# A change to a kernel

A Trainium2 kernel in Tile. Each change is traced through the code before it is run; then its result is given, and at the end why.

## The inputs

From the reference program:

~~~python
D_MODEL = 1024
BATCH = 1
SEQ = 256
DEPTH = 2
RET_HEAD_DIM = 128
RET_WIDTH = D_MODEL // 2
RET_HEADS = RET_WIDTH // RET_HEAD_DIM
HGRN_HEAD_DIM = 128
HGRN_WIDTH = D_MODEL - RET_WIDTH
HGRN_HEADS = HGRN_WIDTH // HGRN_HEAD_DIM
MIX_WIDTH = RET_WIDTH + HGRN_WIDTH
IN_WIDTHS = [RET_WIDTH] * 4 + [HGRN_WIDTH] * 5
IN_COLS = sum(IN_WIDTHS)
RET_CHUNK = 128
HGRN_CHUNK = 64
ROPE_BASE = 10000.0
N_EXPERTS = 16
CAPACITY_FACTOR = 2
EXPERT_FF = 1024
NORM_EPS = 1e-6
GRID_W = 64
CTX_LEN = 256
N_MIXERS = 2
N_POOL_GROUPS = 4
POOL_WINDOWS = (2, 4, 8, 16)
POOL_GROUP_DIM = D_MODEL // N_POOL_GROUPS
HEAD_DIM = 128
N_Q_HEADS = D_MODEL // HEAD_DIM
N_KV_HEADS = 2
Q_PER_KV = N_Q_HEADS // N_KV_HEADS
QKV_DIM = (N_Q_HEADS + 2 * N_KV_HEADS) * HEAD_DIM
ROPE_THETA = 10000.0
Q_BLOCK = 128
D_FF = 4 * D_MODEL
N_MOD = 6
EPS = 1e-6
N_POOL_LAYERS = (DEPTH + 1) // 2
N_ATTN_LAYERS = DEPTH // 2
_drawn_inputs = setup_inputs
def setup_inputs(seed=0):
    out = dict(first_inputs(seed))
    for name, value in second_inputs(seed + 1).items():
        if name != "x":
            out[name + "_2"] = value
    return out
def setup_inputs(seed=0):
    import zlib
    import numpy as np
    out = dict(_drawn_inputs(seed))
    spreads = {}
    factors = {'ret_norm_g': 3.622,
     'hgrn_norm_g': 3.33,
     'lower_bounds': 7.72,
     'norm2_g': 2.814,
     'final_norm_g': 2.946,
     'g_mix_pre_2': 3.313,
     'g_mlp_post_2': 2.847,
     'g_q_2': 8.0,
     'g_k_2': 8.0,
     'g_mix_post_2': 5.041,
     'pool_scale_2': 2.768}
    for name, (base, spread) in spreads.items():
        noise = np.random.default_rng([zlib.crc32(name.encode()), seed]).standard_normal(out[name].shape)
        drawn = base * np.exp(spread * noise) if base else spread * noise
        out[name] = __import__('jax').numpy.asarray(drawn.astype(out[name].dtype))
    for name, factor in factors.items():
        out[name] = (out[name] * factor).astype(out[name].dtype)
    return out
~~~

## The kernel

This version passes the check below. Parts that the changes do not touch are left out, as marked.

~~~python
from contextlib import ExitStack
import numpy as np
import concourse.bass as bass
import concourse.tile as tile
from concourse import mybir
from concourse.masks import make_identity
from concourse._compat import with_exitstack
F32 = mybir.dt.float32
F32R = mybir.dt.float32r
U8 = mybir.dt.uint8
AF = mybir.ActivationFunctionType
ALU = mybir.AluOpType
AX = mybir.AxisListType
P = 128
T = 256
D = 1024
KT = D // P
DEPTH = 2
HEADS = 4
NE = 16
CAP = 32
EPS = 1e-6
QS = 128 ** -0.5
WINDOWS = (2, 4, 8, 16)
LEVELS = (1, 2, 4, 8, 16, 32)
RING = 15
COLS = {}
_at = 0
for _n, _w in (("norm1", 16), ("norm2", 16), ("final", 8), ("mix_pre", 16), ("mix_post", 16), ("mlp_pre", 16),
               ("mlp_post", 16), ("pool_scale", 8), ("ret", 8), ("hgrn", 8), ("lower", 8), ("b_ada", 96), ("cond", 16)):
    COLS[_n] = (_at, _at + _w)
    _at += _w
NCOLS = _at
def rr(ap):
    return ap.bitcast(F32R)
@with_exitstack
def tile_two_blocks(ctx: ExitStack, tc: tile.TileContext, ap, out, taps=None, stop=None):
    nc = tc.nc
    PE, ACT, DVE, POOL, SP = nc.tensor, nc.scalar, nc.vector, nc.gpsimd, nc.sync
    cst = ctx.enter_context(tc.tile_pool(name="cst", bufs=1))
    ring = ctx.enter_context(tc.tile_pool(name="ring", bufs=RING))
    wsp = ctx.enter_context(tc.tile_pool(name="wsp", bufs=3))
    wk = ctx.enter_context(tc.tile_pool(name="wk", bufs=1))
    sm = ctx.enter_context(tc.tile_pool(name="sm", bufs=2))
    psb = ctx.enter_context(tc.tile_pool(name="psb", bufs=2, space=bass.MemoryType.PSUM))
    psm = ctx.enter_context(tc.tile_pool(name="psm", bufs=4, space=bass.MemoryType.PSUM))
    counter = [0]
    def nm(s):
        counter[0] += 1
        return f"{s}_{counter[0]}"
    def w8(tag):
        return wk.tile([P, 2048], F32, tag=tag, name=nm(tag))
    def w4(tag):
        return wk.tile([P, 1024], F32, tag=tag, name=nm(tag))
    def small(n, tag, dt=F32, parts=P, bufs=2):
        return sm.tile([parts, n], dt, tag=tag, name=nm(tag), bufs=bufs)
    def big():
        return psb.tile([P, 1024], F32, tag="big", name=nm("big"))
    def med():
        return psm.tile([P, 512], F32, tag="med", name=nm("med"))
    def tap(name, t):
        if taps is not None and name in taps:
            SP.dma_start(taps[name], t)
    def slab(src, n=1024, **split):
        t = ring.tile([P, 1024], F32, tag="slab", name=nm("slab"))
        v = t[:, :n]
        if split:
            v = v.rearrange("p (a b) -> p a b", **split)
        SP.dma_start(v, src)
        return t
    def split(t):
        hi = wsp.tile([P, 1024], F32, tag="wh", name=nm("wh"))
        ACT.copy(rr(hi), t)
        lo = wsp.tile([P, 1024], F32, tag="wl", name=nm("wl"))
        DVE.tensor_tensor(rr(lo), t, hi, op=ALU.subtract)
# ... lines 76 to 78 left out
    def split_k1(w, k):
        return split(slab(w[k * P:(k + 1) * P, :]))
    def mm3(ps, a, b, first, last, fresh=True):
# ... lines 82 to 106 left out
    mod = cst.tile([P, DEPTH, 2, 48], F32, name="mod")
    lbc = cst.tile([P, 2, HEADS], F32, name="lbc")
    def col(name, i, n):
        a = COLS[name][0] + i
        return cols[:, a:a + n]
# ... lines 112 to 117 left out
    def rstd_of(src, n, junk):
        ss = small(1, "ss")
        ACT.activation(junk[:, :n], src, AF.Square, accum_out=ss)
        return rsqrt(ss, 1, n)
    def normalize(src, dst, junk):
        for tt in range(2):
            r = rstd_of(src[:, tt, :], D, junk)
            DVE.tensor_scalar(dst[:, tt, :], src[:, tt, :], r, None, op0=ALU.mult)
    def transposed(src, ks, evac):
        ks = list(ks)
        for i in range(0, len(ks), 2):
            ps = med()
            for j, k in enumerate(ks[i:i + 2]):
                for tt in range(2):
                    PE.transpose(ps[:, j * T + tt * P:j * T + (tt + 1) * P], src(tt, k), ident)
            for j, k in enumerate(ks[i:i + 2]):
                evac(k, ps[:, j * T:(j + 1) * T])
# ... lines 135 to 140 left out
    def xT_pair():
        H = wk.tile([P, KT, T], F32, tag="xh", name=nm("xh"))
        L = wk.tile([P, KT, T], F32, tag="xl", name=nm("xl"))
        return H, L
# ... lines 145 to 151 left out
    def rows(c, tag):
        r = w4(tag)
        for half in range(2):
            ps = med()
            for j in range(4):
                k = half * 4 + j
                PE.matmul(ps[:, j * P:(j + 1) * P], c[:, k:k + 1].to_broadcast([P, P]), ident, start=True, stop=True)
            ACT.copy(r[:, half * 512:(half + 1) * 512], ps)
        return r
    def out_linear(acc, w, H, L):
        for kk in range(KT):
            wh, wl = split_k1(w, kk)
            for tt in range(2):
                a = (H[:, kk, tt * P:(tt + 1) * P], L[:, kk, tt * P:(tt + 1) * P])
                for half in range(2):
                    o = half * 512
                    mm3(acc[tt][:, o:o + 512], a, (wh[:, o:o + 512], wl[:, o:o + 512]), kk == 0, kk == KT - 1)
    def lower_bounds():
        a, b = col("lower", 0, 4), col("lower", 4, 4)
        m = small(4, "lbm")
        DVE.tensor_tensor(m, a, b, op=ALU.max)
        e = small(8, "lbe")
        DVE.tensor_tensor(e[:, 0:4], a, m, op=ALU.subtract)
        DVE.tensor_tensor(e[:, 4:8], b, m, op=ALU.subtract)
        ACT.activation(e, e, AF.Exp)
        s = small(4, "lbs")
        DVE.tensor_tensor(s, e[:, 0:4], e[:, 4:8], op=ALU.add)
        DVE.reciprocal(s, s)
        DVE.tensor_tensor(e[:, 0:4], e[:, 0:4], s, op=ALU.mult)
        DVE.tensor_tensor(e[:, 4:8], e[:, 4:8], s, op=ALU.mult)
# ... lines 182 to 188 stand in the diff
        normalize(h, xn.rearrange("p (a d) -> p a d", a=2), junk)
# ... lines 190 to 199 stand in the diff
                    kk = k2 * 2 + k
                    first, last = kk == 0, kk == KT - 1
                    if token:
                        for tt in range(2):
                            a = (xh[:, kk, tt * P:(tt + 1) * P], xl[:, kk, tt * P:(tt + 1) * P])
                            mm3(out_ps[tt], a, (wh[:, k * 512:(k + 1) * 512], wl[:, k * 512:(k + 1) * 512]), first, last)
                    else:
# ... lines 207 to 212 stand in the diff
        q2, kd = QD[:, :1024], QD[:, 1024:]
        ps = chunk(4, False)
        sg = w4("w5")
        for i in range(2):
            sl = slice(i * 512, (i + 1) * 512)
            ACT.activation(sg[:, sl], ps[:, sl], AF.Sigmoid)
            DVE.scalar_tensor_tensor(q2[:, sl], ps[:, sl], QS, sg[:, sl], op0=ALU.mult, op1=ALU.mult)
        for d in range(2):
# ... lines 221 to 223 left out
            for i in range(2):
                sl = slice(i * 512, (i + 1) * 512)
                ACT.activation(f[:, sl], ps[:, sl], AF.Sigmoid)
                ACT.activation(kf[:, sl], ps[:, sl], AF.Sigmoid, scale=-1.0)
            if l > 0:
                for i in range(HEADS):
                    sl = slice(i * T, (i + 1) * T)
                    DVE.tensor_scalar(f[:, sl], f[:, sl], lbc[:, 1, i:i + 1], lbc[:, 0, i:i + 1], op0=ALU.mult, op1=ALU.add)
                    DVE.tensor_scalar(kf[:, sl], kf[:, sl], lbc[:, 1, i:i + 1], None, op0=ALU.mult)
        DVE.tensor_tensor(kd, KKv[:, 0, :], KKv[:, 1, :], op=ALU.add)
        DVE.tensor_tensor(QQv[:, 1, :], q2, FB2[:, :1024], op=ALU.mult)
        DVE.tensor_tensor(QQv[:, 0, :], q2, FB2[:, 1024:], op=ALU.mult)
        def lvl(t, b, start, n):
            base = t[:, start:start + 1]
            p0 = list(list(base.ap)[0])
            return bass.AP(base.tensor, base.offset, [p0, [2 * b, n // (2 * b)], [1024 + b, 2], [1, b]])
        ST = w8("d2").rearrange("p (s h t) -> p s h t", s=2, h=HEADS)
        def scores(lhs, rhs, mask):
            for tt in range(2):
                ps = med()
                for i in range(HEADS):
                    o = i * T + tt * P
                    PE.matmul(ps[:, i * P:(i + 1) * P], lhs[:, o:o + P], rhs(o), start=True, stop=True)
                dst = ST[:, tt, :, tt * P:(tt + 1) * P]
                src = ps.rearrange("p (h t) -> p h t", h=HEADS)
                if mask is None:
                    ACT.copy(dst, src)
                else:
                    DVE.copy_predicated(dst, masks[:, mask, :].unsqueeze(1).to_broadcast([P, HEADS, P]), src)
        tf, tb = FB2[:, :1024], FB2[:, 1024:]
        tot = [w4("t0"), w4("t1")]
        def level_products(b):
            kb = w4("w4")
            ACT.copy(kb.rearrange("p (n c i) -> p n c i", c=2, i=b), lvl(KK, b, 0, 1024))
            return kb
        def double(b, tf, tb, n):
            nb = 1024 // (2 * b)
            QP, QSv = (QQv[:, d, :].rearrange("p (n c i) -> p n c i", c=2, i=b) for d in (1, 0))
            KS, KP = (KKv[:, d, :].rearrange("p (n c i) -> p n c i", c=2, i=b) for d in (0, 1))
            tfv = tf.rearrange("p (n c) -> p n c", c=2)
            tbv = tb.rearrange("p (n c) -> p n c", c=2)
            def upd(x, y):
                DVE.tensor_tensor(x, x, y.to_broadcast([P, nb, b]), op=ALU.mult)
            upd(QP[:, :, 1, :], tfv[:, :, 0:1])
            upd(KS[:, :, 0, :], tfv[:, :, 1:2])
            upd(QSv[:, :, 0, :], tbv[:, :, 1:2])
            upd(KP[:, :, 1, :], tbv[:, :, 0:1])
            o = tot[n % 2]
            nf, nb_ = o[:, :nb], o[:, 512:512 + nb]
            POOL.tensor_tensor(nf, tfv[:, :, 0], tfv[:, :, 1], op=ALU.mult)
# ... lines 274 to 292 stand in the diff
                    o = i * T + tt * P
                    PE.matmul(ps[:, i * P:(i + 1) * P], kb[:, o:o + P], lvl(QQ, b, o, P), start=True, stop=True)
                dst = ST[:, tt, :, tt * P:(tt + 1) * P]
                src = ps.rearrange("p (h t) -> p h t", h=HEADS)
                if n == 0:
                    ACT.copy(dst, src)
                else:
                    DVE.copy_predicated(dst, masks[:, n, :].unsqueeze(1).to_broadcast([P, HEADS, P]), src)
            state = double(b, state[0], state[1], n)
            if n == 0:
                scores(kd, lambda o: q2[:, o:o + P], 0)
        for a, lhs, rhs in ((0, KKv[:, 0, :], QQv[:, 1, :]), (1, KKv[:, 1, :], QQv[:, 0, :])):
            ps = med()
            for i in range(HEADS):
                o, u = i * T + a * P, i * T + (1 - a) * P
                PE.matmul(ps[:, i * P:(i + 1) * P], lhs[:, o:o + P], rhs[:, u:u + P], start=True, stop=True)
            ACT.copy(ST[:, a, :, (1 - a) * P:(2 - a) * P], ps.rearrange("p (h t) -> p h t", h=HEADS))
        def evac2(ps2, dst, silu):
            for tt in range(2):
                sl = slice(tt * 512, (tt + 1) * 512)
                if silu:
                    s = w4("w5")
                    ACT.activation(s[:, :512], ps2[tt], AF.Sigmoid)
                    DVE.tensor_tensor(dst[:, sl], ps2[tt], s[:, :512], op=ALU.mult)
                else:
                    ACT.copy(dst[:, sl], ps2[tt])
        QK = w8("d5")
        for d in range(2):
            ps2 = chunk(d, True)
            for tt in range(2):
                pv = ps2[tt].rearrange("p (h c i) -> p h c i", h=HEADS, c=2)
                t = w4("w5")
                t1 = t[:, :512].rearrange("p (h c i) -> p h c i", h=HEADS, c=2)
                t2 = t[:, 512:].rearrange("p (h c i) -> p h c i", h=HEADS, c=2)
                for c in range(2):
                    cs, sn = (rot[:, tt, x, :].unsqueeze(1).to_broadcast([P, HEADS, 64]) for x in range(2))
# ... lines 329 to 334 left out
        for d in range(2):
            def put(k, ps, d=d):
                ACT.copy(QT[:, d * 1024 + k * T:d * 1024 + (k + 1) * T], ps)
# ... lines 338 to 350 left out
        rgs, hi, hgs = w4("w2"), w4("w1"), w4("w3")
# ... lines 352 to 355 left out
        for tt in range(2):
# ... lines 357 to 363 left out
            ss = small(4, "ss4")
            DVE.tensor_reduce(ss, sq[:, :512].rearrange("p (h d) -> p h d", h=HEADS), axis=AX.X, op=ALU.add)
            r = rsqrt(ss, 4, P)
            o = RH[:, tt * 512:(tt + 1) * 512]
            DVE.tensor_tensor(o.rearrange("p (h d) -> p h d", h=HEADS), ps.rearrange("p (h d) -> p h d", h=HEADS),
                              r.unsqueeze(2).to_broadcast([P, HEADS, P]), op=ALU.mult)
            DVE.tensor_tensor(o, o, rgs[:, tt * 512:(tt + 1) * 512], op=ALU.mult)
        for tt in range(2):
            ps = med()
            for i in range(HEADS):
                for st in range(2):
                    PE.matmul(ps[:, i * P:(i + 1) * P], ST[:, st, i, tt * P:(tt + 1) * P],
                              hi[:, st * 512 + i * P:st * 512 + (i + 1) * P], start=st == 0, stop=st == 1)
            sq = w4("w5")
            r = rstd_of(ps, 512, sq)
            DVE.scalar_tensor_tensor(RH[:, 1024 + tt * 512:1024 + (tt + 1) * 512], ps, r, hgs[:, tt * 512:(tt + 1) * 512],
                                     op0=ALU.mult, op1=ALU.mult)
        mh, ml = xT_pair()
        def gain(k):
            return col("ret", l * 4 + k, 1) if k < 4 else col("hgrn", l * 4 + k - 4, 1)
        def src(tt, k):
            o = (k // 4) * 1024 + tt * 512 + (k % 4) * P
            return RH[:, o:o + P]
        transposed(src, range(KT), to_hl(mh, ml, gain))
        acc = [big(), big()]
        out_linear(acc, w_out, mh, ml)
        for tt in range(2):
# ... lines 391 to 397 stand in the diff
        xT = wk.tile([P, KT, T], F32, tag="xh", name=nm("xh"))
        def put(k, ps):
            ACT.activation(xT[:, k, :], ps, AF.Copy, scale=col("norm2", l * 8 + k, 1))
        transposed(lambda tt, k: xnv[:, tt, k * P:(k + 1) * P], range(KT), put)
        wr = small(KT * NE, "wr", bufs=1).rearrange("p (k e) -> p k e", k=KT)
        POOL.dma_start(wr, ap["w_router"][l].rearrange("(k p) e -> p k e", p=P))
        aff = small(2 * NE, "aff").rearrange("p (a e) -> p a e", a=2)
        lg = med()
        for tt in range(2):
            for k in range(KT):
                PE.matmul(lg[:, tt * NE:(tt + 1) * NE], xT[:, k, tt * P:(tt + 1) * P], wr[:, k, :], start=k == 0, stop=k == KT - 1)
        lgv = lg[:, :2 * NE].rearrange("p (a e) -> p a e", a=2)
        mx = small(2, "mx")
        DVE.tensor_reduce(mx, lgv, axis=AX.X, op=ALU.max)
        DVE.tensor_tensor(aff, lgv, mx.unsqueeze(2).to_broadcast([P, 2, NE]), op=ALU.subtract)
        ACT.activation(aff, aff, AF.Exp)
        se = small(2, "se")
        DVE.tensor_reduce(se, aff, axis=AX.X, op=ALU.add)
        DVE.reciprocal(se, se)
        DVE.tensor_tensor(aff, aff, se.unsqueeze(2).to_broadcast([P, 2, NE]), op=ALU.mult)
        pa = med()
        for tt in range(2):
            PE.transpose(pa[:NE, tt * P:(tt + 1) * P], aff[:, tt, :], ident)
        rt = w4("w3")
        work, chosen, pos = (rt[:NE, i * T:(i + 1) * T] for i in range(3))
        ACT.copy(work, pa[:NE, :T])
        m8 = small(8, "m8", parts=NE)
        for _ in range(CAP // 8):
            DVE.max(m8, work)
            DVE.match_replace(work, m8, work, -1.0)
        DVE.tensor_scalar(chosen, work, 0.0, None, op0=ALU.is_lt)
        DVE.tensor_tensor_scan(pos, chosen, zrow, 0.0, op0=ALU.add, op1=ALU.add)
        DVE.tensor_tensor(pos, pos, chosen, op=ALU.mult)
        pp = med()
        for tt in range(2):
# ... lines 433 to 436 left out
        for tt in range(2):
            o = one[:, tt * 512:(tt + 1) * 512]
            DVE.tensor_tensor(rr(o).rearrange("p (e s) -> p e s", e=NE), iota.unsqueeze(1).to_broadcast([P, NE, CAP]),
                              posT[:, tt * NE:(tt + 1) * NE].unsqueeze(2).to_broadcast([P, NE, CAP]), op=ALU.is_equal)
        xh8, xl8 = w8("d3"), w8("d5")
        ACT.copy(rr(xh8), xn)
        DVE.tensor_tensor(rr(xl8), xn, xh8, op=ALU.subtract)
        xe = [w8("d0"), w8("d1")]
        for k in range(KT):
            ps = med()
            for tt in range(2):
                for i, x in enumerate((xh8, xl8)):
                    o = tt * D + k * P
                    PE.matmul(ps, rr(x[:, o:o + P]), rr(one[:, tt * 512:(tt + 1) * 512]), start=tt == 0 and i == 0, stop=tt == 1 and i == 1)
            dst = xe[k // 4][:, (k % 4) * 512:(k % 4 + 1) * 512]
            g = col("norm2", l * 8 + k, 1)
            if k % 2:
                ACT.activation(dst, ps, AF.Copy, scale=g)
            else:
                DVE.tensor_scalar(dst, ps, g, None, op0=ALU.mult)
        for tt in range(2):
            DVE.tensor_tensor(gat[:, tt * 512:(tt + 1) * 512].rearrange("p (e s) -> p e s", e=NE),
                              one[:, tt * 512:(tt + 1) * 512].rearrange("p (e s) -> p e s", e=NE),
                              aff[:, tt, :].unsqueeze(2).to_broadcast([P, NE, CAP]), op=ALU.mult)
        pg = w4("w2")
        for i in range(2):
            ps = med()
            for j in range(2):
                g = i * 2 + j
# ... lines 466 to 471 stand in the diff
                for half in range(2):
                    for j in range(4):
                        PE.matmul(dst[32 * j:32 * j + 32, half * 512:(half + 1) * 512], act(k, j), sl[j][:, half * 512:(half + 1) * 512],
                                  start=k == 0, stop=k == KT - 1, skip_group_check=True)
        for g in range(4):
            def xe_l(k8, j):
                o = (k8 % 4) * 512 + (4 * g + j) * CAP
# ... lines 479 to 484 stand in the diff
                sl = slice(half * 512, (half + 1) * 512)
# ... lines 486 to 491 stand in the diff
            hT = w4("w5")
            for i in range(2):
                ps = med()
                for j in range(4):
                    o = (i * 4 + j) * P
                    PE.transpose(ps[:, j * P:(j + 1) * P], hid[:, o:o + P], ident)
                ACT.copy(hT[:, i * 512:(i + 1) * 512], ps)
            Y = big()
            expert_mm(Y, ap["w_down"], lambda f, j: hT[:, f * P + j * 32:f * P + (j + 1) * 32], g)
            ye = w4("t0")
            for half in range(2):
                sl = slice(half * 512, (half + 1) * 512)
                ACT.copy(ye[:, sl], Y[:, sl])
                for tt in range(2):
# ... lines 506 to 513 stand in the diff
        cc = col("cond", 0, 16).rearrange("p (k r) -> p k r", r=2)
        sg = small(16, "scs").rearrange("p (k r) -> p k r", r=2)
        ACT.activation(sg, cc, AF.Sigmoid)
        DVE.tensor_tensor(sc[:, :, 0:2], cc, sg, op=ALU.mult)
        for third in range(3):
            ps = med()
            for k in range(KT):
                s = [slab(ap["w_ada"][l, k * P:(k + 1) * P, third * 2048 + i * 1024:third * 2048 + (i + 1) * 1024]) for i in range(2)]
# ... lines 522 to 527 stand in the diff
                PE.transpose(pt[:, i * P:(i + 1) * P], t[:, i * P:(i + 1) * P], ident)
            pv = pt.rearrange("p (i j c) -> p j i c", i=4, j=4)
# ... lines 530 to 535 stand in the diff
        return g
    def gate_rows(l, r, c, post, tag):
# ... lines 538 to 547 stand in the diff
    def add_normed(x, tt, y, grow, junk):
        r = rstd_of(y, D, junk)
        t = junk
        for half in range(2):
# ... lines 552 to 591 stand in the diff
                ps = med()
                for g2 in range(2):
                    g = half * 2 + g2
                    for k in range(2):
                        kk = 2 * g + k
                        a = (dh[:, kk, tt * P:(tt + 1) * P], dl[:, kk, tt * P:(tt + 1) * P])
                        o = (2 * g2 + k) * 256
                        wh, wl = wp[half]
# ... lines 600 to 607 stand in the diff
            wh, wl = split_k2(ap["w_mlp_in"][l], k2, c)
            for k in range(2):
                kk = k2 * 2 + k
                for f in range(4):
                    o = k * 512 + f * P
                    mm3(ph[f // 2][:, (f % 2) * T:(f % 2 + 1) * T], (wh[:, o:o + P], wl[:, o:o + P]), (H[:, kk, :], L[:, kk, :]), kk == 0, kk == KT - 1, f % 2 == 0)
        hh, hl = w4(tg[0]), w4(tg[1])
        for i in range(2):
            sl = slice(i * 512, (i + 1) * 512)
            r, sq = small(512, "relu", bufs=1), small(512, "relu2", bufs=1)
            ACT.activation(r, ph[i], AF.Relu)
            DVE.tensor_tensor(sq, r, r, op=ALU.mult)
            ACT.copy(rr(hh[:, sl]), sq)
            DVE.tensor_tensor(rr(hl[:, sl]), sq, hh[:, sl], op=ALU.subtract)
        return hh, hl
    def mlp_out_mm(ps, hid, w, tt, half, f, first, last):
        hh, hl = hid
        o, u = f * T + tt * P, half * 512
        mm3(ps, (hh[:, o:o + P], hl[:, o:o + P]), (w[0][:, u:u + 512], w[1][:, u:u + 512]), first, last)
    def mlp_lat(l, H, L, tags):
        acc = [big(), big()]
        def out_part(c, hid):
            for f in range(4):
                w = split_k1(ap["w_mlp_out"][l], c * 4 + f)
                for tt in range(2):
                    for half in range(2):
                        mlp_out_mm(acc[tt][:, half * 512:(half + 1) * 512], hid, w, tt, half, f, c == 0 and f == 0, c == 7 and f == 3)
        prev = None
        for c in range(8):
            hid = mlp_in(l, c, H, L, tags[c % 2])
            if prev is not None:
                out_part(c - 1, prev)
            prev = hid
        out_part(7, prev)
        return acc
    ctx_x = ctx_acc = None
    kvc = cst.tile([P, 4, T], F32, name="kvc")
    def qkv_chunk(H, L, c):
        out_ps = [med(), med()]
# ... lines 647 to 663 left out
    def rope(src, nh, tt, dst, junk):
# ... lines 665 to 667 left out
        t1, t2 = view(junk[:, :n]), view(junk[:, 512:512 + n])
        s, d = view(src), view(dst)
        for c in range(2):
            cs, sn = (axial[:, tt, x, :].rearrange("p (a i) -> p a i", a=2).unsqueeze(1).to_broadcast([P, nh, 2, 32]) for x in range(2))
# ... lines 672 to 675 left out
    def ctx_kv(H, L, tg):
        ps2 = qkv_chunk(H, L, 2)
        kn = w4(tg)
        for tt in range(2):
            head_norm(ps2[tt], 2, 1, kn[:, tt * 256:(tt + 1) * 256], kn[:, 512:])
            ACT.copy(kvc[:, 2 + tt, :], ps2[tt][:, 256:])
        def put(k, ps):
            ACT.copy(kvc[:, k, :], ps)
        transposed(lambda tt, k: kn[:, tt * 256 + k * P:tt * 256 + (k + 1) * P], range(2), put)
    def attention(x):
        l = 1
        H, L = modulated(x, l, 0, 0, "mix_pre", w8("d0"), w4("w5"))
# ... lines 688 to 694 left out
        for c in (2, 0, 1):
# ... lines 696 to 699 left out
            for tt in range(2):
                junk = w4("w5")
# ... lines 702 to 706 left out
            def put(k, ps):
                ACT.copy(kTv[:, k, T:] if c == 2 else qTv[:, c * 4 + k, :], ps)
            transposed(lambda tt, k: qn[:, tt * n + k * P:tt * n + (k + 1) * P], range(nh), put)
        oh, ol = xT_pair()
        for i in range(8):
            kv = i // 4
            pT = w8("d2" if i % 2 else "d3").rearrange("p (k t) -> p k t", k=4, t=512)
            pr = w4("w2" if i % 2 else "w3")
            for tt in range(2):
                ps = med()
                PE.matmul(ps, qTv[:, i, tt * P:(tt + 1) * P], kTv[:, kv, :], start=True, stop=True)
                mx = small(2, "amx", bufs=4)
                DVE.tensor_reduce(mx[:, 0:1], ps, axis=AX.X, op=ALU.max)
                DVE.tensor_scalar(mx[:, 1:2], mx[:, 0:1], -QS, None, op0=ALU.mult)
                se = small(2, "ase", bufs=4)
                pv = pr[:, tt * 512:(tt + 1) * 512]
                ACT.activation(pv, ps, AF.Exp, bias=mx[:, 1:2], scale=QS, accum_out=se[:, 0:1])
                DVE.reciprocal(se[:, 1:2], se[:, 0:1])
                DVE.tensor_scalar(pv, pv, se[:, 1:2], None, op0=ALU.mult)
                pt = med()
                for k in range(4):
                    PE.transpose(pt[:, k * P:(k + 1) * P], pv[:, k * P:(k + 1) * P], ident)
                ACT.copy(pT[:, :, tt * P:(tt + 1) * P], pt.rearrange("p (k t) -> p k t", k=4))
            po = med()
            for k in range(4):
                PE.matmul(po[:, :T], Vv[:, k, kv * P:(kv + 1) * P], pT[:, k, :T], start=k == 0, stop=k == 3)
            ACT.copy(rr(oh[:, i, :]), po[:, :T])
            DVE.tensor_tensor(rr(ol[:, i, :]), po[:, :T], oh[:, i, :], op=ALU.subtract)
        grow = gate_rows(l, 0, 2, "mix_post", "w0")
        acc = [big(), big()]
# ... lines 737 to 804 stand in the diff
    c = {}
    half = 64
    inv = (np.float32(10000.0) ** (-np.arange(half, dtype=f) / f(half))).astype(f)
    ang = np.arange(T, dtype=f)[:, None] * inv[None, :]
    c["rot"] = np.stack([np.cos(ang), np.sin(ang)], 1).reshape(2, P, P).transpose(1, 0, 2).reshape(P, 256)
    inv = np.power(f(10000.0), -np.arange(0, half, 2, dtype=f) / f(half)).astype(f)
    t = np.arange(T)
    ang = np.concatenate([(t // 64).astype(f)[:, None] * inv, (t % 64).astype(f)[:, None] * inv], 1)
    c["axial"] = np.stack([np.cos(ang), np.sin(ang)], 1).reshape(2, P, P).transpose(1, 0, 2).reshape(P, 256)
    lg = np.log1p(-(2.0 ** (-5.0 - np.arange(HEADS))))
    dist = np.abs(np.arange(384)[None, :] - 128 - np.arange(P)[:, None])
    c["decay"] = np.concatenate([np.exp(g * dist) * QS for g in lg], 1)
    s = np.arange(P)
    m = [s[:, None] == s[None, :]]
    for b in (2, 4, 8, 16, 32, 64):
        m.append((s[:, None] // (2 * b) == s[None, :] // (2 * b)) & (s[:, None] // b != s[None, :] // b))
    c["masks"] = np.stack(m, 1).reshape(P, 7 * P)
    c["iota"] = np.broadcast_to(np.arange(1, CAP + 1), (P, CAP))
# ... lines 823 to 830 stand in the diff
        return a.reshape(-1, P).T
    n = {"norm1": "norm1_g", "norm2": "norm2_g", "final": "final_norm_g", "mix_pre": "g_mix_pre_2", "mix_post": "g_mix_post_2",
         "mlp_pre": "g_mlp_pre_2", "mlp_post": "g_mlp_post_2", "pool_scale": "pool_scale_2", "ret": "ret_norm_g",
         "hgrn": "hgrn_norm_g", "lower": "lower_bounds", "b_ada": "b_ada_2"}
    i = {k: np.asarray(v) for k, v in i.items()}
    parts = [columns(i[n[k]]) for k in COLS if k != "cond"]
    cond = np.stack([columns(i["c_2"]), columns(i["c_ctx_2"])], 2).reshape(P, 16)
    a = {"cols": np.concatenate(parts + [cond], 1), "x": i["x"][0], "ctx": i["ctx_2"][0], "w_in": i["w_in"], "w_out": i["w_out"],
         "w_router": i["w_router"], "w_gate": i["w_gate"], "w_up": i["w_up"], "w_down": i["w_down"], "w_ada": i["w_ada_2"],
         "w_pool": i["w_pool_2"][0], "w_qkv": i["w_qkv_2"][0], "g_q": i["g_q_2"], "g_k": i["g_k_2"], "w_o": i["w_o_2"][0],
         "w_mlp_in": i["w_mlp_in_2"], "w_mlp_out": i["w_mlp_out_2"]}
    a.update(constants())
    return {k: np.ascontiguousarray(v) for k, v in a.items()}
def kernel(**inputs):
# ... lines 845 to 851 left out
    out = nc.dram_tensor("out_0_dram", (T, D), F32, kind="ExternalOutput").ap()
# ... lines 853 to 855 left out
    return r.results[0]["out_0_dram"].reshape(1, T, D)
~~~

## The check

Each version is built for the chip and then run in the instruction-level simulator with its race detector on. The run must end, and the outputs must be finite and agree with the reference within bounds. A version can fail by a data race, a semaphore race, a deadlock, NaN or inf, wrong values, a read of memory that it has not written, or a refusal by the build. The simulator fills memory that was never written with NaN and refuses most reads of bytes that still belong to an earlier tile. Tile gives a tile its slot at its first write; tiles of one tag take their slots in the order in which the code first writes them, while other ready work may be reordered; a deadlock over slots is found when the kernel is built.

## Change 1, to the kernel above

~~~diff
--- before.py
+++ after.py
@@ -182,7 +182,7 @@
         DVE.tensor_tensor(s, e[:, 0:4], e[:, 4:8], op=ALU.add)
         DVE.tensor_tensor(lbc[:, 0, :], s, e[:, 0:4], op=ALU.subtract)
         DVE.tensor_scalar(lbc[:, 1, :], lbc[:, 0, :], -1.0, 1.0, op0=ALU.mult, op1=ALU.add)
-    def mixer(l):
+    def mixer(l, fill):
         w_in, w_out = ap["w_in"][l], ap["w_out"][l]
         xh, xl = xT_pair()
         xn, junk = w8("d0"), w4("w5")
@@ -190,10 +190,8 @@
         transposed(lambda tt, k: xn[:, tt * D + k * P:tt * D + (k + 1) * P], range(KT),
                    to_hl(xh, xl, lambda k: col("norm1", l * 8 + k, 1)))
         def chunk(c, token):
-            if token:
-                out_ps = [med(), med()]
-            else:
-                out_ps = big()
+            acc = big()
+            out_ps = [acc[:, :512], acc[:, 512:]] if token else acc
             for k2 in range(4):
                 wh, wl = split_k2(w_in, k2, c)
                 for k in range(2):
@@ -207,6 +205,7 @@
                         for i in range(HEADS):
                             o = k * 512 + i * P
                             mm3(out_ps[:, i * T:(i + 1) * T], (wh[:, o:o + P], wl[:, o:o + P]), (xh[:, kk, :], xl[:, kk, :]), first, last, i % 2 == 0)
+            fill()
             return out_ps
         QQ, KK, FB2, QD = w8("d0"), w8("d1"), w8("d3"), w8("d4")
         QQv, KKv = (t.rearrange("p (a x) -> p a x", a=2) for t in (QQ, KK))
@@ -274,19 +273,8 @@
             POOL.tensor_tensor(nb_, tbv[:, :, 0], tbv[:, :, 1], op=ALU.mult)
             return nf, nb_
         state = [tf, tb]
-        first_kb = []
-        def do_level(n, b):
-            kb = level_products(b)
-            mask = None if b == 64 else n + 1
-            scores(kb, lambda o: lvl(QQ, b, o, P), mask)
-        pend = []
         for n, b in enumerate((1, 2, 4, 8, 16, 32, 64)):
             kb = level_products(b)
-            pend.append((n, b, kb))
-            if n == 0:
-                pass
-            lv = pend.pop()
-            ps_l = []
             for tt in range(2):
                 ps = med()
                 for i in range(HEADS):
@@ -391,7 +379,7 @@
             for half in range(2):
                 sl = slice(half * 512, (half + 1) * 512)
                 DVE.tensor_tensor(h[:, tt, sl], h[:, tt, sl], acc[tt][:, sl], op=ALU.add)
-    def moe(l, filler):
+    def moe_route(l):
         xn, junk = w8("d2"), w4("w5")
         xnv = xn.rearrange("p (a d) -> p a d", a=2)
         normalize(h, xnv, junk)
@@ -466,6 +454,8 @@
                 for tt in range(2):
                     PE.transpose(ps[:, j * T + tt * P:j * T + (tt + 1) * P], gat[:, tt * 512 + g * P:tt * 512 + (g + 1) * P], ident)
             ACT.copy(pg[:, i * 512:(i + 1) * 512], ps)
+        return xe, pg
+    def moe_experts(l, xe, pg, filler):
         def expert_mm(dst, w, act, g):
             for k in range(KT):
                 sl = [slab(w[l, 4 * g + j, k * P:(k + 1) * P, :]) for j in range(4)]
@@ -479,6 +469,7 @@
                 return xe[k8 // 4][:, o:o + CAP]
             G, U = big(), big()
             expert_mm(G, ap["w_gate"], xe_l, g)
+            filler(3 * g)
             sg = w4("w3")
             hid = w4("w4")
             for half in range(2):
@@ -486,6 +477,7 @@
                 ACT.activation(sg[:, sl], G[:, sl], AF.Sigmoid)
                 DVE.tensor_tensor(sg[:, sl], G[:, sl], sg[:, sl], op=ALU.mult)
             expert_mm(U, ap["w_up"], xe_l, g)
+            filler(3 * g + 1)
             for half in range(2):
                 sl = slice(half * 512, (half + 1) * 512)
                 DVE.tensor_tensor(hid[:, sl], U[:, sl], sg[:, sl], op=ALU.mult)
@@ -506,8 +498,8 @@
                     ps = med()
                     PE.matmul(ps, pg[:, g * T + tt * P:g * T + (tt + 1) * P], ye[:, sl], start=True, stop=True)
                     DVE.tensor_tensor(h[:, tt, sl], h[:, tt, sl], ps, op=ALU.add)
-            filler(g)
-    def ada(l):
+            filler(3 * g + 2)
+    def ada_steps(l):
         t = w4("t1")
         sc = t[:, 512:768].rearrange("p (k m) -> p k m", k=KT)
         DVE.memset(sc, 0.0)
@@ -522,6 +514,8 @@
                 for j in range(4):
                     PE.matmul(ps[32 * j:32 * j + 32, :], sc[:, k, :], s[j // 2][:, (j % 2) * 512:(j % 2 + 1) * 512],
                               start=k == 0, stop=k == KT - 1, skip_group_check=True)
+                if k < KT - 1:
+                    yield
             ACT.copy(t[:, :512], ps)
             pt = med()
             for i in range(4):
@@ -530,6 +524,7 @@
             b = col("b_ada", l * 48 + third * 16, 16).rearrange("p (j i) -> p j i", j=4)
             for r in range(2):
                 DVE.tensor_tensor(mod[:, l, r, third * 16:(third + 1) * 16].rearrange("p (j i) -> p j i", j=4), pv[:, :, :, r], b, op=ALU.add)
+            yield
     def mod_gain(l, r, c, pre):
         g = small(8, "mg", bufs=4)
         DVE.scalar_tensor_tensor(g, mod[:, l, r, c * 8:(c + 1) * 8], 1.0, col(pre, l * 8, 8), op0=ALU.add, op1=ALU.mult)
@@ -538,10 +533,10 @@
         g = small(8, "gg", bufs=4)
         DVE.tensor_tensor(g, mod[:, l, r, c * 8:(c + 1) * 8], col(post, l * 8, 8), op=ALU.mult)
         return rows(g, tag)
-    def modulated(x, l, r, c, pre, xn, junk):
+    def modulated(x, l, r, c, pre, xn, junk, pair=None):
         xv = xn.rearrange("p (a d) -> p a d", a=2)
         normalize(x, xv, junk)
-        H, L = xT_pair()
+        H, L = pair or xT_pair()
         transposed(lambda tt, k: xv[:, tt, k * P:(k + 1) * P], range(KT),
                    to_mod(H, L, mod_gain(l, r, c + 1, pre), mod[:, l, r, c * 8:(c + 1) * 8]))
         return H, L
@@ -552,40 +547,33 @@
             sl = slice(half * 512, (half + 1) * 512)
             DVE.scalar_tensor_tensor(t[:, sl], y[:, sl], r, grow[:, sl], op0=ALU.mult, op1=ALU.mult)
             POOL.tensor_tensor(x[:, tt, sl], x[:, tt, sl], t[:, sl], op=ALU.add)
-    def pool_mix(x, r, tg):
+    def pool_mix(x, r, grow, srow, tg, final=None):
         l = 0
-        xn, junk = w8(tg[0]), w4(tg[3])
-        xv = xn.rearrange("p (a d) -> p a d", a=2)
-        normalize(x, xv, junk)
-        gain, shift = mod_gain(l, r, 1, "mix_pre"), mod[:, l, r, 0:8]
-        dh, dl = xT_pair()
-        rc = slab(ap["counts"], n=1024)
-        W = T + 16
+        xm = w8(tg[0])
+        xv = xm.rearrange("p (a d) -> p a d", a=2)
+        band = [slab(ap["band"][i]) for i in range(2)]
+        for tt in range(2):
+            if final is not None:
+                q = rstd_of(x[:, tt, :], D, w4(tg[2 + tt]))
+                DVE.scalar_tensor_tensor(x[:, tt, :], x[:, tt, :], q, final, op0=ALU.mult, op1=ALU.mult)
+            q = rstd_of(x[:, tt, :], D, w4(tg[2 + tt]))
+            DVE.scalar_tensor_tensor(xv[:, tt, :], x[:, tt, :], q, grow, op0=ALU.mult, op1=ALU.mult)
+            for half in range(2):
+                sl = slice(half * 512, (half + 1) * 512)
+                POOL.tensor_tensor(xv[:, tt, sl], xv[:, tt, sl], srow[:, sl], op=ALU.add)
+        dh, dl = xT_pair() if r == 0 else (w8(t).rearrange("p (k t) -> p k t", k=KT) for t in tg[4:6])
         for g in range(4):
-            w = WINDOWS[g]
-            buf = w8(tg[1])
-            pad, s2 = (buf[:, i * 2 * W:(i + 1) * 2 * W].rearrange("p (k t) -> p k t", k=2) for i in range(2))
-            POOL.memset(pad, 0.0)
-            def put(k, ps):
-                DVE.tensor_scalar(pad[:, k % 2, 8:8 + T], ps, gain[:, k:k + 1], shift[:, k:k + 1], op0=ALU.mult, op1=ALU.add)
-            transposed(lambda tt, k: xv[:, tt, k * P:(k + 1) * P], (2 * g, 2 * g + 1), put)
-            DVE.tensor_tensor(s2[:, :, 0:W - 1], pad[:, :, 0:W - 1], pad[:, :, 1:W], op=ALU.add)
-            cur, n, step = s2, W - 1, 2
-            tmp = w8(tg[2])
-            alt = [tmp[:, i * 2 * W:(i + 1) * 2 * W].rearrange("p (k t) -> p k t", k=2) for i in range(2)]
-            while step < w:
-                nxt = alt[(step // 2) % 2]
-                DVE.tensor_tensor(nxt[:, :, 0:n - step], cur[:, :, 0:n - step], cur[:, :, step:n], op=ALU.add)
-                cur, n, step = nxt, n - step, step * 2
-            o = 8 - w // 2
-            d = tmp[:, 4 * W:4 * W + 2 * T].rearrange("p (k t) -> p k t", k=2)
-            DVE.tensor_tensor(d, cur[:, :, o:o + T], rc[:, g * T:(g + 1) * T].unsqueeze(1).to_broadcast([P, 2, T]), op=ALU.mult)
-            DVE.tensor_tensor(d, d, pad[:, :, 8:8 + T], op=ALU.subtract)
-            ACT.copy(rr(dh[:, 2 * g:2 * g + 2, :]), d)
-            DVE.tensor_tensor(rr(dl[:, 2 * g:2 * g + 2, :]), d, dh[:, 2 * g:2 * g + 2, :], op=ALU.subtract)
+            ps = med()
+            for j in range(2):
+                k = 2 * g + j
+                for tt in range(2):
+                    PE.matmul(ps[:, j * T:(j + 1) * T], xv[:, tt, k * P:(k + 1) * P], band[tt][:, g * T:(g + 1) * T], start=tt == 0, stop=tt == 1)
+            pv = ps.rearrange("p (k t) -> p k t", k=2)
+            ACT.copy(rr(dh[:, 2 * g:2 * g + 2, :]), pv)
+            DVE.tensor_tensor(rr(dl[:, 2 * g:2 * g + 2, :]), pv, dh[:, 2 * g:2 * g + 2, :], op=ALU.subtract)
         wp = [split(slab(ap["w_pool"][2 * i:2 * i + 2].rearrange("g (k p) e -> p (g k) e", p=P), a=4)) for i in range(2)]
-        scale = rows(col("pool_scale", 0, 8), tg[3])
-        grow = gate_rows(l, r, 2, "mix_post", tg[4])
+        scale = rows(col("pool_scale", 0, 8), tg[1][0])
+        gate = gate_rows(l, r, 2, "mix_post", tg[1][1])
         y = w8(tg[0])
         for tt in range(2):
             for half in range(2):
@@ -600,8 +588,7 @@
                         mm3(ps[:, g2 * 256:(g2 + 1) * 256], a, (wh[:, o:o + 256], wl[:, o:o + 256]), k == 0, k == 1)
                 o = tt * D + half * 512
                 DVE.tensor_tensor(y[:, o:o + 512], ps, scale[:, half * 512:(half + 1) * 512], op=ALU.mult)
-            junk = w4(tg[5])
-            add_normed(x, tt, y[:, tt * D:(tt + 1) * D], grow, junk)
+            add_normed(x, tt, y[:, tt * D:(tt + 1) * D], gate, w4(tg[2 + tt]))
     def mlp_in(l, c, H, L, tg):
         ph = [med(), med()]
         for k2 in range(4):
@@ -737,68 +724,92 @@
         out_linear(acc, ap["w_o"], oh, ol)
         for tt in range(2):
             add_normed(x, tt, acc[tt], grow, w4("w5"))
+    def stepper(gens):
+        def take(n):
+            for _ in range(n):
+                if not gens:
+                    return
+                try:
+                    next(gens[0])
+                except StopIteration:
+                    gens.pop(0)
+        return take
+    cs = {}
+    def ctx_mlp_in(c):
+        cs["hid"] = mlp_in(0, c, cs["H"], cs["L"], ("w0", "w1"))
+    def ctx_mlp_out(c):
+        for fp in range(2):
+            w = [split_k1(ap["w_mlp_out"][0], c * 4 + fp * 2 + f) for f in range(2)]
+            for tt in range(2):
+                for half in range(2):
+                    ps = med()
+                    for f in range(2):
+                        mlp_out_mm(ps, cs["hid"], w[f], tt, half, fp * 2 + f, f == 0, f == 1)
+                    a = cs["acc"][:, tt, half * 512:(half + 1) * 512]
+                    if c == 0 and fp == 0:
+                        ACT.copy(a, ps)
+                    else:
+                        DVE.tensor_tensor(a, a, ps, op=ALU.add)
+    def view8(t):
+        return t.rearrange("p (k t) -> p k t", k=KT)
+    def ctx_fill(n):
+        if n == 0:
+            cs["x"] = w8("d2").rearrange("p (a d) -> p a d", a=2)
+            SP.dma_start(cs["x"], ap["ctx"].rearrange("(a p) d -> p a d", p=P))
+            g = rows(mod_gain(0, 1, 1, "mix_pre"), "w0")
+            s = rows(mod[:, 0, 1, 0:8], "w1")
+            pool_mix(cs["x"], 1, g, s, ("d3", ("w0", "w1"), "t1", "t1", "d4", "d5"))
+            tap("ca", cs["x"])
+            cs["H"], cs["L"] = modulated(cs["x"], 0, 1, 3, "mlp_pre", w8("d3"), w4("t1"), (view8(w8("d4")), view8(w8("d5"))))
+            cs["acc"] = w8("d3").rearrange("p (a d) -> p a d", a=2)
+        elif n >= 2:
+            c, part = divmod(n - 2, 2)
+            (ctx_mlp_out if part else ctx_mlp_in)(c)
     lower_bounds()
-    mixer(0)
+    gens0, gens1 = [ada_steps(0)], [ada_steps(1)]
+    take0, take1 = stepper(gens0), stepper(gens1)
+    mixer(0, lambda: take0(2))
     tap("mix0", h)
     if stop == "mix0":
         return
-    ada(0)
-    ada(1)
-    cs = {}
-    def filler0(g):
-        if g == 0:
-            cs["x"] = w8("d4").rearrange("p (a d) -> p a d", a=2)
-            SP.dma_start(cs["x"], ap["ctx"].rearrange("(a p) d -> p a d", p=P))
-            pool_mix(cs["x"], 1, ("d2", "d3", "d5", "w0", "w1", "t1"))
-            tap("ca", cs["x"])
-            cs["H"], cs["L"] = modulated(cs["x"], 0, 1, 3, "mlp_pre", w8("d2"), w4("w0"))
-            cs["acc"] = w8("d5").rearrange("p (a d) -> p a d", a=2)
-        for c in (2 * g, 2 * g + 1):
-            hid = mlp_in(0, c, cs["H"], cs["L"], ("w0", "w1"))
-            for fp in range(2):
-                w = [split_k1(ap["w_mlp_out"][0], c * 4 + fp * 2 + f) for f in range(2)]
-                for tt in range(2):
-                    for half in range(2):
-                        ps = med()
-                        for f in range(2):
-                            mlp_out_mm(ps, hid, w[f], tt, half, fp * 2 + f, f == 0, f == 1)
-                        a = cs["acc"][:, tt, half * 512:(half + 1) * 512]
-                        if c == 0 and fp == 0:
-                            ACT.copy(a, ps)
-                        else:
-                            DVE.tensor_tensor(a, a, ps, op=ALU.add)
-        if g == 3:
-            grow = gate_rows(0, 1, 5, "mlp_post", "w0")
-            for tt in range(2):
-                add_normed(cs["x"], tt, cs["acc"][:, tt, :], grow, w4("t1"))
-            tap("cb", cs["x"])
-            H, L = modulated(cs["x"], 1, 1, 0, "mix_pre", w8("d2"), w4("w0"))
-            ctx_kv(H, L, "w1")
-    moe(0, filler0)
+    r = moe_route(0)
+    take0(30)
+    moe_experts(0, *r, lambda n: None)
     tap("moe0", h)
-    if stop == "moe0":
-        return
-    mixer(1)
+    mixer(1, lambda: take1(2))
     tap("mix1", h)
-    moe(1, lambda g: None)
+    r = moe_route(1)
+    take1(30)
+    moe_experts(1, *r, ctx_fill)
     tap("moe1", h)
-    grow = rows(col("final", 0, 8), "w0")
+    final = rows(col("final", 0, 8), "w2")
+    g = rows(mod_gain(0, 0, 1, "mix_pre"), "w3")
+    s = rows(mod[:, 0, 0, 0:8], "w4")
+    pool_mix(h, 0, g, s, ("d0", ("w3", "w4"), "w5", "t0"), final)
+    tap("xa0", h)
+    for c in (5, 6, 7):
+        ctx_mlp_in(c)
+        ctx_mlp_out(c)
+    H, L = modulated(h, 0, 0, 3, "mlp_pre", w8("d0"), w4("w5"))
+    gate = gate_rows(0, 0, 5, "mlp_post", "t0")
+    acc = mlp_lat(0, H, L, (("w0", "w1"), ("w2", "w3")))
+    cgate = gate_rows(0, 1, 5, "mlp_post", "w4")
     for tt in range(2):
-        r = rstd_of(h[:, tt, :], D, w4("w5"))
-        DVE.scalar_tensor_tensor(h[:, tt, :], h[:, tt, :], r, grow, op0=ALU.mult, op1=ALU.mult)
-    tap("fin", h)
-    pool_mix(h, 0, ("d0", "d1", "d2", "w0", "w1", "w5"))
-    tap("xa0", h)
-    for l in range(2):
-        if l == 1:
-            attention(h)
-            tap("xa1", h)
-        H, L = modulated(h, l, 0, 3, "mlp_pre", w8("d0"), w4("w5"))
-        grow = gate_rows(l, 0, 5, "mlp_post", "w4")
-        acc = mlp_lat(l, H, L, (("w0", "w1"), ("w2", "w3")))
-        for tt in range(2):
-            add_normed(h, tt, acc[tt], grow, w4("w5"))
-        tap(f"xb{l}", h)
+        add_normed(cs["x"], tt, cs["acc"][:, tt, :], cgate, w4("t1"))
+    tap("cb", cs["x"])
+    H, L = modulated(cs["x"], 1, 1, 0, "mix_pre", w8("d3"), w4("t1"), (view8(w8("d4")), view8(w8("d5"))))
+    ctx_kv(H, L, "w4")
+    for tt in range(2):
+        add_normed(h, tt, acc[tt], gate, w4("w5"))
+    tap("xb0", h)
+    attention(h)
+    tap("xa1", h)
+    H, L = modulated(h, 1, 0, 3, "mlp_pre", w8("d0"), w4("w5"))
+    gate = gate_rows(1, 0, 5, "mlp_post", "w4")
+    acc = mlp_lat(1, H, L, (("w0", "w1"), ("w2", "w3")))
+    for tt in range(2):
+        add_normed(h, tt, acc[tt], gate, w4("w5"))
+    tap("xb1", h)
     SP.dma_start(out.rearrange("(a p) d -> p a d", p=P), h)
 def constants():
     f = np.float32
@@ -823,8 +834,9 @@
     r = []
     for w in WINDOWS:
         lo, hi = np.clip(t - w // 2, 0, T), np.clip(t + w - w // 2, 0, T)
-        r.append(1.0 / (hi - lo))
-    c["counts"] = np.broadcast_to(np.concatenate(r), (P, 1024))
+        inside = (t[:, None] >= lo[None, :]) & (t[:, None] < hi[None, :])
+        r.append(np.where(inside, 1.0 / (hi - lo)[None, :], 0.0) - np.eye(T))
+    c["band"] = np.concatenate(r, 1).reshape(2, P, 1024)
     return {k: np.ascontiguousarray(v.astype(f)) for k, v in c.items()}
 def arrays_of(i):
     def columns(a):
~~~

### Trace

1. The hunks in order.
- `mixer(l, fill)`: a callback parameter is added.
- `chunk`: token chunks now use two halves of one `big()` instead of two `med()`; `fill()` runs before the return.
- Level loop: dead `do_level`, `pend` and `ps_l` are dropped.
- `moe` is split into `moe_route`, returning `xe, pg`, and `moe_experts`; the filler index runs 0 to 11.
- `ada` becomes the generator `ada_steps`, holding `t = w4("t1")` and a `med()` across yields.
- `modulated` gains `pair`.
- `pool_mix` uses a band matmul and new tags.
- Main body: `stepper`, `ctx_fill`, new ordering; ctx work spans the `moe(1)` experts and the tail.
- `constants`: `counts` becomes `band`, [2, 128, 1024].

2. Token chunks. `big()` is [P, 1024] F32, 4096 bytes, so two banks. `acc[:, :512]` and `acc[:, 512:]` are one 2 KiB bank each. `mm3` writes 512 columns into each half, so one matmul stays in one bank. `psb` with 2 buffers takes 4 banks and `psm` with 4 takes the other 4; these counts are unchanged. The consumers, `evac2` and the rotary loop, use `ps2[tt]`, [P, 512], which still fits. This closes.

3. Level loop removal. `first_kb`, `pend`, `lv` and `ps_l` feed nothing in the printed loop. `level_products`, the matmuls, the evacuations and `double` stay as they were. No data dependency goes with them.

4. How far the generator advances. `take0(2)` calls `next` twice per chunk. A third has 7 yields for k = 0..6, and an eighth after its final evacuation, so three thirds make 24 steps. Printed chunks ahead of the level loop: `chunk(4, False)`, then one per trip of `for d in range(2):`, whose chunk line is left out, though `ps` is consumed there per d. That is 3 fills and 6 steps, k = 0..5 of third 0. Even if all 9 chunks were run first, 18 steps would leave the generator unfinished, so `take0(30)` is needed after `moe_route(0)`.

5. Who owns tag `t1`? The first `next` executes `t = w4("t1")` and `DVE.memset(sc, 0.0)`, which is that tile's first write, in the fill of `chunk(4, False)`. Pool `wk` has `bufs=1`, so this tile holds the only `t1` slot. Its later accesses include every `PE.matmul(ps[32 * j:...], sc[:, k, :], ...)` in all three thirds, and `ACT.copy(t[:, :512], ps)` with the transposes reading `t`. Its release therefore comes only after third 2, whose last step lies in `take0(30)`.

6. Does the mixer need `t1` meanwhile? The unchanged line is `tot = [w4("t0"), w4("t1")]`, and `double` does `o = tot[n % 2]`. By hand:
- n = 0: `o` is `t0`. POOL writes `nf` [P, 512] and `nb_` [P, 512] there; nothing is needed of `t1`.
- n = 1: `o` is `t1`. `POOL.tensor_tensor(nf, ...)` is the first write of the second `t1` tile, and needs the slot that the generator's `t` holds.
- n = 2: `upd` reads `state`, the tile in `t1`, to scale QQ and KK.
- n = 3: `level_products(8)` copies KK after those updates, and the matmuls read QQ.
Thus n = 3's scores cannot start until `t` is released.

7. Could the scheduler instead run the rest of the generator early, freeing `t`, and so avoid a cycle? Its steps k = 6, 7 of third 0 are traced in the fill of `chunk(0, True)`, after the level loop. They need slabs and the already open `ps`, and might be pulled ahead. Then comes `pt = med()` for third 0, and later `ps = med()` for thirds 1 and 2. All are new tiles of tag `med`, and tiles of one tag are first written in code order. Levels n = 3, 4, 5, 6 each write two `med` tiles earlier in the code. So `pt` must follow n = 3's `med`.

8. The cycle. n = 1's POOL write of `tot[1]` waits on the release of `t`. That release waits on the transposes into `pt` and the matmuls of thirds 1 and 2. Those wait on `med` tiles first written after n = 3's. n = 3's `med` waits on kb and QQ after n = 2's `upd`, which reads `tot[1]`. Each link is a printed line, and the cycle does not depend on schedule. More `med` buffers would not break it, since the order is by tag. The left-out lines 221 to 223 could only change which step the generator has reached, and step 4 shows it cannot be finished.

9. Could another route free `t1`, for example `t` being dropped at the new `w4("t1")` call? The slot is taken at first write, not at the call, and the accesses of `t` continue after the loop by the generator's own reference. The Trainium skill does not give the order in which tiles of one tag are first written; the order of tags above decides.

10. MoE split. `xe` and `pg` are returned and passed through `*r`; `gat` is consumed before the return. Filler indices `3 * g` to `3 * g + 2` run 0..11; `divmod(n - 2, 2)` for n = 2..11 gives c = 0..4, and the tail does c = 5, 6, 7. Each chunk is done once.

11. Pooling. `band` has value 1/(hi-lo) minus identity, rows s and columns t. The matmul contracts s over two tiles with `start=tt == 0, stop=tt == 1`, output [P, 256], four of them interleaved in sequential groups in one bank. The j = 0 group ends before j = 1 starts, so the second start clearing the bits of the bank, as the Trainium skill's PSUM page describes, costs nothing. `DVE.tensor_tensor(..., pv, dh, ...)` has one PSUM input, which is legal. POOL's adds touch only SBUF tiles.

12. Tail tags. `cs["x"]` in `d2`, `acc` in `d3`, and H and L in `d4`, `d5` last until `ctx_kv`; `attention`, which takes `d2` and `d3`, comes after. `pool_mix(h, ...)` uses `d0`, `w3`, `w4`, `w5`, `t0` and the `xh`/`xl` pair. No overlap shows there.

13. Forecast. The `t1` cycle in `mixer(0)` is met first, and on every schedule, when slots are allotted as the kernel is built; `mixer(1)` with `take1` repeats the same shape. The later hunks show no printed fault. The expected outcome is a deadlock over the single `t1` slot.

Verdict before the run: it deadlocks (chance of passing: 5 in 100).

### Result

The version deadlocked.

~~~text
DeadlockException: Deadlock detected!
Tile wr_1077_5244 (needed by I-5245, InstDMACopy from kernel.py::391) is waiting for a slot of tag 'wr' of pool 'sm' (bufs=1); all of that tag's slots are held by wr_303_1738.
Tile t1_80_612 (needed by I-663, InstTensorTensor from kernel.py::272) is waiting for a slot of tag 't1' of pool 'wk' (bufs=1); all of that tag's slots are held by t1_36_298.
Tile slab_213_1312 (needed by I-1313, InstDMACopy from kernel.py::69) is waiting for a slot of tag 'slab' of pool 'ring' (bufs=15); all of that tag's slots are held by slab_141_963, slab_142_965, slab_143_971, slab_144_973, slab_166_1096, slab_167_1098, slab_168_1104, slab_169_1106, slab_170_1114, slab_171_1116, slab_193_1215, slab_194_1217, slab_195_1223, slab_196_1225, slab_212_1310.
If the tiles on a line above must be live at the same time, raise bufs= for their tag or give some of them another tag.
  line 865, in kernel: with tile.TileContext(nc) as tc:
~~~

## Trying a fix

Steps 5 to 8 found this: `t1_36_298` is the generator's `t`; `t1_80_612`, wanted by I-663, is `tot[1]`. The `wr` and `slab` lines show work stuck behind it. `ada_steps` needs separate storage; `w0` may serve left-out lines, so one ring slot pays for it.

~~~diff
--- before.py
+++ after.py
@@ -24,5 +24,5 @@
 WINDOWS = (2, 4, 8, 16)
 LEVELS = (1, 2, 4, 8, 16, 32)
-RING = 15
+RING = 14
 COLS = {}
 _at = 0
@@ -501,5 +501,5 @@
             filler(3 * g + 2)
     def ada_steps(l):
-        t = w4("t1")
+        t = wk.tile([P, 768], F32, tag="ada", name=nm("ada"))
         sc = t[:, 512:768].rearrange("p (k m) -> p k m", k=KT)
         DVE.memset(sc, 0.0)
~~~

The generator's tile no longer shares a slot with `tot[1]`, so the levels finish and later `med` tiles follow in order. Columns up to 768 cover every use of `t`. The new tag takes 3 KiB per partition and the lost slab returns 4 KiB, so the total falls. Each generator ends at its `take` of 30 before the next writes. An open `ps` leaves three `med` buffers. A hidden second fault in the tail remains the main risk. Chance of passing: 83 in 100.

The patched version passed the check.

The build accepts the order and the check passes, so the `t1` wait is gone and no second fault shows; the patched version was not run on a chip. Separate storage cures the fault for both `ada_steps(0)` and `ada_steps(1)`. It gives up one `ring` slot, hence some room for slabs in flight. That `w0` serves left-out lines was a guess behind the choice of place; whether `RING = 14` is needed was not tested alone.

## Why change 1 failed

With one slot, a tag's next tile cannot be written until the last use of the tile before it, and tiles of one tag are first written in code order; the check states the second rule. A generator's tile kept across yields thereby blocks code traced between its steps that first writes a tile of that tag; here its release in turn waits on `med` tiles that come after those of the blocked levels. Before the change `ada(0)` ran whole after `mixer(0)`, so no `t1` tile of it was open across the levels.

On a chip. The build stops while the instructions are being ordered, so no program exists and nothing reaches a chip.

The trace in hindsight. Steps 5 to 8 decided it. Step 12 is false in saying that `cs["x"]` in `d2` and `acc` in `d3` last until `ctx_kv`: `cs["acc"]` is last read by `add_normed`, before the second `modulated` takes `w8("d3")`. That call makes the last read of `cs["x"]` and writes a new pair in `d4`, `d5`; only this pair lasts until `ctx_kv`. Step 4 counted six steps before the level loop with a chunk line left out; its bound of 18 against 24 carries the argument without it. Step 9's remark on the Trainium skill lends the argument nothing; the order of tags stands in the check. Step 11's "interleaved" is wrong: the four matmuls into one `ps` are two groups of two, one after the other, as its next sentence assumes. The trace did not foresee the `slab` and `wr` waits. The patched version keeps the hunks of steps 10 to 12, so their conclusion that `pool_mix` and the context tags bring no fault is borne out in the simulator.

To carry over. When a straight-line block becomes a generator interleaved with other code, list every tile it keeps open across a yield, and check whether the interleaved code needs more tiles of the same tag than the slots left to it, and whether the generator's remaining steps, which must release the tile, wait on that code.
